# A change to a kernel

A Trainium2 kernel in raw Bass. Each change is traced through the code before it is run; then its result is given, and at the end why.

## The inputs

From the reference program:

~~~python
D_MODEL = 1024
BATCH = 1
SEQ = 512
DEPTH = 1
DEC_BATCH = 8
DEC_SEQ = 8
PAST_LEN = 4096
PAGE_SIZE = 128
RET_HEADS = 4
RET_DK = 128
RET_DV = 128
GLA_HEADS = 4
GLA_DK = 64
GLA_DV = 128
GLA_GATE_RANK = 16
GLA_GATE_NORM = 16.0
CHUNK = 64
ROPE_BASE = 10000.0
N_EXPERTS = 64
TOP_K = 8
N_GROUPS = 8
TOPK_GROUPS = 4
EXPERT_FF = 256
SHARED_FF = 256
ROUTED_SCALE = 2.5
MOE_BLOCK = 128
EPS = 1e-6
RET_QK_W = RET_HEADS * RET_DK
RET_V_W = RET_HEADS * RET_DV
GLA_QK_W = GLA_HEADS * GLA_DK
GLA_V_W = GLA_HEADS * GLA_DV
MIX_W = RET_V_W + GLA_V_W
IN_WIDTHS = (RET_QK_W, RET_QK_W, RET_V_W, RET_V_W,
             GLA_QK_W, GLA_QK_W, GLA_V_W, GLA_V_W, GLA_GATE_RANK)
IN_W = sum(IN_WIDTHS)
IN_SPLITS = tuple(int(s) for s in np.cumsum(IN_WIDTHS)[:-1])
kernel_name = "hybrid_retention_gla_moe_step"
_drawn_inputs = setup_inputs
def setup_inputs(seed: int = 0) -> dict:
    key = jax.random.key(seed)
    ks = jax.random.split(key, 32)
    f32 = jnp.float32
    def nrm(k, shape, scale):
        return jax.random.normal(k, shape, f32) * scale
    L = DEPTH
    D = D_MODEL
    return {
        "x_prompt": nrm(ks[0], (BATCH, SEQ, D), 1.0),
        "x_sample": nrm(ks[1], (DEC_BATCH, DEC_SEQ, D), 1.0),
        "state_ret": nrm(ks[2], (L, DEC_BATCH, RET_HEADS, RET_DK, RET_DV), 0.5),
        "state_gla": nrm(ks[3], (L, DEC_BATCH, GLA_HEADS, GLA_DK, GLA_DV), 1.0),
        "c_prompt": nrm(ks[4], (BATCH, D), 1.0),
        "c_sample": nrm(ks[5], (DEC_BATCH, D), 1.0),
        "w_ada": nrm(ks[6], (L, D, 6 * D), 0.2 * D ** -0.5),
        "b_ada": nrm(ks[7], (L, 6 * D), 0.02),
        "norm_pre_mix": 1.0 + nrm(ks[8], (L, D), 0.05),
        "norm_post_mix": 1.0 + nrm(ks[9], (L, D), 0.05),
        "norm_pre_ffn": 1.0 + nrm(ks[10], (L, D), 0.05),
        "norm_post_ffn": 1.0 + nrm(ks[11], (L, D), 0.05),
        "w_in": nrm(ks[12], (L, D, IN_W), D ** -0.5),
        "gla_gate_up": nrm(ks[13], (L, GLA_GATE_RANK, GLA_QK_W), GLA_GATE_RANK ** -0.5),
        "gla_gate_bias": nrm(ks[14], (L, GLA_QK_W), 0.1),
        "ret_norm_w": 1.0 + nrm(ks[15], (L, RET_HEADS, RET_DV), 0.05),
        "ret_norm_b": nrm(ks[16], (L, RET_HEADS, RET_DV), 0.02),
        "gla_norm_w": 1.0 + nrm(ks[17], (L, GLA_HEADS, GLA_DV), 0.05),
        "w_out": nrm(ks[18], (L, MIX_W, D), MIX_W ** -0.5),
        "w_router": nrm(ks[19], (L, D, N_EXPERTS), D ** -0.5),
        "router_bias": nrm(ks[20], (L, N_EXPERTS), 0.01),
        "w_exp_gate": nrm(ks[21], (L, N_EXPERTS, D, EXPERT_FF), D ** -0.5),
        "w_exp_up": nrm(ks[22], (L, N_EXPERTS, D, EXPERT_FF), D ** -0.5),
        "w_exp_down": nrm(ks[23], (L, N_EXPERTS, EXPERT_FF, D), EXPERT_FF ** -0.5),
        "w_sh_gate": nrm(ks[24], (L, D, SHARED_FF), D ** -0.5),
        "w_sh_up": nrm(ks[25], (L, D, SHARED_FF), D ** -0.5),
        "w_sh_down": nrm(ks[26], (L, SHARED_FF, D), SHARED_FF ** -0.5),
    }
def setup_inputs(seed=0):
    import zlib
    import numpy as np
    out = dict(_drawn_inputs(seed))
    spreads = {}
    factors = {'norm_post_mix': 6.328,
     'norm_pre_ffn': 2.808,
     'norm_post_ffn': 8.0,
     'ret_norm_w': 6.888,
     'ret_norm_b': 8.0,
     'gla_norm_w': 5.802}
    for name, (base, spread) in spreads.items():
        noise = np.random.default_rng([zlib.crc32(name.encode()), seed]).standard_normal(out[name].shape)
        drawn = base * np.exp(spread * noise) if base else spread * noise
        out[name] = jnp.asarray(drawn.astype(out[name].dtype))
    for name, factor in factors.items():
        out[name] = (out[name] * factor).astype(out[name].dtype)
    return out
~~~

## The kernel

This version passes the check below. Parts that the changes do not touch are left out, as marked.

~~~python
import concourse.bass as bass
from concourse import mybir
from concourse.alu_op_type import AluOpType as ALU
from contextlib import ExitStack
import numpy as np
F32 = mybir.dt.float32
F32R = mybir.dt.float32r
BF16 = mybir.dt.bfloat16
I32 = mybir.dt.int32
U32 = mybir.dt.uint32
ACT = mybir.ActivationFunctionType
AX = mybir.AxisListType
P = 128
D = 1024
KT = D // P
SEQ, SB, SS = 512, 8, 8
# ... lines 17 to 19 left out
NT = PT + 1
# ... lines 21 to 32 left out
IN_W = C_GA + RANK
# ... lines 34 to 39 left out
NCOND = 1 + SB
# ... lines 41 to 54 left out
PARTS = ((0, 4), (4, SPLIT))
# ... lines 56 to 138 left out
def hybrid_step(nc, x_prompt, x_sample, state_ret, state_gla, c_prompt, c_sample, w_ada, b_ada, norm_pre_mix,
# ... lines 140 to 143 left out
    with ctx:
# ... lines 145 to 151 left out
        GW = 300
        NG = IN_W // GW
# ... lines 154 to 191 left out
        cond = region(_consts["dret"][0] + D, D, rows=NCOND)
        NC1 = KT // 2
# ... lines 194 to 198 left out
        scale1 = region(_consts["dret_s"][0] + 3 * KT, KT, NCOND)
        shift1 = region(_consts["dret_s"][0] + 3 * KT + KT * NCOND, KT, NCOND)
# ... lines 201 to 206 left out
        condT = sb("condT", [P, KT, NCOND])
# ... lines 208 to 306 left out
        ps = ctx.enter_context(nc.psum_tensor("ps", [P, 8, 512], F32))
        xT_ps = ps[:, 4:6, :].rearrange("p b (q n) -> p (b q) n", n=XQ)[:, :, 0:T]
        s_const = sem("consts_in")
# ... lines 310 to 316 left out
        s_cTs = sem("condT_ready")
        s_mod = sem("mod_psum")
        s_mod_ev = sem("mod_rows_ready")
# ... lines 320 to 329 left out
        s_wlo = sem("w_in_low_ready")
# ... lines 331 to 340 left out
        s_v = sem("vector_step")
# ... lines 342 to 418 left out
        s_kept = sem("slot_info_kept_ready")
        s_idx = sem("gather_index_ready")
        s_xg = [sem("x_rows_in0"), sem("x_rows_in1")]
        s_xt = sem("xT_psum")
        s_xth = sem("xT_high_and_raw_ready")
        s_xtl = sem("xT_low_ready")
        s_ghi = sem("w_gate_up_high_ready")
        s_glo = sem("w_gate_up_low_ready")
        s_gu = sem("gate_up_psum")
        s_si = sem("silu_ready")
        s_act = sem("act_ready")
        s_at = sem("actT_psum")
        s_ath = sem("actT_high_ready")
        s_ate = sem("actT_low_ready")
        s_y = sem("y_psum")
        s_ya = sem("y_rows_ready")
        s_ys = [sem(f"y_rows_out{b}") for b in range(U)]
        s_tick = sem("rows_scattered")
        s_free = sem("y_rows_free")
        s_wt = sem("slot_weight_and_row_ready")
        s_pulse = sem("gpsimd_pulse")
        s_sq = sem("head_squares_ready")
        s_rowtile = sem("row_tile_changed")
        s_yb = [sem(f"rank_rows_in{t}") for t in range(NT)]
        s_add = sem("combined")
        s_q3 = sem("ffn_square_sum")
        s_r3 = sem("ffn_rstd")
        s_fin = sem("out_ready")
        s_out = sem("outputs_stored")
        GS_BANK, GO_BANK = (5, 0), (7, 1)
        D_BANK, END_BANK = 7, 1
        SY_BANK = (0, 2)
        SGU_BANK = (5, 3)
        RT_BANK = (4, 4, 4, 2, 4)
        SHT_BANK = (6, 7, 6, 6, 5)
        GKV_BANK = (6, 6, 6, 6, 6, 5, 5, 5)
        def gla_sample_out(h):
            return ps[h // 2 * NS:(h // 2 + 1) * NS, GO_BANK[h % 2], h * DV:(h + 1) * DV]
        block = ctx.enter_context(nc.Block())
        def tok_rows(a_prompt, a_sample, t):
            return a_prompt[0, t * P:(t + 1) * P, :] if t < PT else a_sample.rearrange("b s d -> (b s) d")
        def last_turn(eng):
            return eng.value_load(tab[0:1, 3, 0:1], min_val=-(-MIN_BLOCKS // U) - 1, max_val=-(-MAX_BLOCKS // U) - 1)
        @block.sync
        def _(sp):
            sp.dma_start(cond[0:1, :], c_prompt[:, :]).then_inc(s_cond, 16)
            sp.dma_start(cond[1:NCOND, :], c_sample[:, :]).then_inc(s_cond, 16)
            sp.dma_start(arena[:, 0:FIRST_W], consts[:, 0:FIRST_W]).then_inc(s_const, 16)
            def load_mod1(c):
# ... lines 468 to 479 stand in the diff
            load_mod1(2)
            sp.wait_ge(s_mod, 1)
            load_mod1(3)
            sp.wait_ge(s_wlo, 1)
            load_win(1)
# ... lines 485 to 496 stand in the diff
            sp.dma_start(s0_ret, state_ret[0].rearrange("b h d v -> d b h v")).then_inc(s_st, 16)
            for c in range(4):
                sp.dma_start(mod2_bias[c * CG:c * CG + 1], b_ada[0:1, 2 * D:6 * D].rearrange("a (g c n) -> a g c n", g=2, c=4)[:, :, c])\
                    .then_inc(s_rows, 16)
            for g, c, w in ((0, 0, norm_post_mix), (1, 0, norm_pre_ffn), (1, 2, norm_post_ffn)):
                for half in range(2):
                    sp.dma_start(mod2[(c + half) * CG:(c + half + 1) * CG, g], w[0:1, half * 512:half * 512 + 512].broadcast_to([CG, 512]))\
                        .then_inc(s_rows, 16)
            def load_mod2(i):
                if i >= 4:
                    sp.wait_ge(s_ada, i - 3)
                g, k = i // KT, i % KT
                sp.dma_start(w_mod2[i % 4].rearrange("p c n -> p (c n)"),
                             w_ada[0, k * P:(k + 1) * P, 2 * D + g * 2 * D:4 * D + g * 2 * D]).then_inc(s_wada[i % 4], 16)
            def store_mod2(g):
                sp.wait_ge(s_fold, NC1 + 1 + g)
                sp.dma_start(mod_rows[g * P:(g + 1) * P, :], mod2[:, g]).then_inc(s_mst, 16)
            mod_row = mod_rows.rearrange("(g c r) n -> g r c n", g=2, c=4)
            mod_all = mod_rows.rearrange("(c r) n -> r c n", c=8)
            def load_w_out(k, n, s):
                sp.dma_start(w_out_buf[:, k:k + n], w_out[0, k * P:(k + n) * P].rearrange("(k p) n -> p k n", p=P)).then_inc(s, 16)
            def store_ret_state(h):
                sp.wait_ge(s_rkve, 2 * h + 2)
                sp.dma_start(ret_s[0, :, h].rearrange("b d v -> d b v"), s0_ret[:, :, h, :]).then_inc(s_out, 16)
            load_mod2(0)
            load_mod2(1)
            for h in range(H):
                sp.dma_start(s0_gla[(h % 2) * GK:(h % 2 + 1) * GK, :, h // 2, :],
                             state_gla[0, :, h].rearrange("b d v -> d b v")).then_inc(s_rows, 16)
            store_ret_state(0)
            sp.wait_ge(s_ro, 2)
            sp.wait_ge(s_rso, 4)
            load_mod2(2)
            for h in range(1, H - 1):
                store_ret_state(h)
            sp.wait_ge(s_ro, H)
            sp.wait_ge(s_rso, 2 * H)
            load_mod2(3)
            sp.wait_ge(s_rste, 1)
            sp.dma_start(ret_p[0, 0].rearrange("h d v -> d h v"), ret_out).then_inc(s_st, 16)
            store_ret_state(H - 1)
            for n, w in enumerate((ret_norm_w, ret_norm_b, gla_norm_w)):
                sp.dma_start(head_w[:, n], w.rearrange("a h v -> a (h v)").broadcast_to([P, RET_W])).then_inc(s_small, 16)
            for i in range(4, 12):
                load_mod2(i)
            sp.wait_ge(s_st, 16 * 2)
            sp.wait_ge(s_gm, NT)
            load_w_out(6, 2, s_wout)
            store_mod2(0)
# ... lines 546 to 633 left out
            with sp.Fori(0, last) as i:
# ... lines 635 to 673 left out
        def _(g):
            steps = [0]
            def step(ins):
                steps[0] += 1
                ins.then_inc(s_g, 1)
                g.wait_ge(s_g, steps[0])
# ... lines 680 to 736 left out
            with g.Fori(1, last) as i:
                turn(i, False)
            turn(last, True)
            g.wait_ge(s_ys[U - 1], 16 * last + 16)
            g.sem_inc(s_tick, 1)
            for n, t in enumerate(LAST_ORDER):
                R = ROWS[t]
                g.wait_ge(s_q3, n + 1)
                inverse_root(rstd[0:R, 3, t:t + 1], ss[0:R, 3, t:t + 1], 1, D, s_r3)
        @block.scalar
        def _(a):
            steps = [0]
            def step(ins):
                steps[0] += 1
                ins.then_inc(s_a, 1)
                a.wait_ge(s_a, steps[0])
            def high_part(g, b):
                a.wait_ge(s_win, 16 * g + 16)
                if not (isinstance(g, int) and g < 2):
                    a.wait_ge(s_pj, g * NT - NT)
                a.activation(w_hi[b][:, :, :], w_in_buf, ACT.Copy).then_inc(s_whi, 1)
            a.sem_inc(s_pj_ev, PT)
            a.sem_inc(s_ya, 1)
            a.wait_ge(s_cond, 32)
            a.activation(cond, cond, ACT.Silu).then_inc(s_silu, 1)
            def square(t):
                R = ROWS[t]
                if t < 2:
                    a.wait_ge(s_x[t], 16)
                elif t < PT:
                    a.wait_ge(s_fx, 16)
                else:
                    a.wait_ge(s_rows, 32)
                if t:
                    a.wait_ge(s_ss, t)
                a.activation(square_junk[0:R], x_tile[t][0:R], ACT.Square, accum_out=ss[0:R, 0, t:t + 1]).then_inc(s_ss, 1)
            def xT_first_half(t):
                R = ROWS[t]
                a.wait_ge(s_tr, 2 * t + 1)
                a.activation(xT[:, 0:4, t * P:t * P + R], ps[:, 2 * (t % 2)].rearrange("p (k r) -> p k r", k=4)[:, :, 0:R],
                             ACT.Copy).then_inc(s_hT, 1)
            def mod1_rows(c):
                a.wait_ge(s_mod, c + 1)
                if c >= 2:
                    a.wait_ge(s_mod_T, c - 1)
                a.activation(mod1[c % 2], ps[:, 5 + c % 2], ACT.Copy).then_inc(s_mod_ev, 1)
            def hT_high_part(c):
                a.wait_ge(s_fold, c + 1)
                if c == 0:
                    a.wait_ge(s_hT, NT)
# ... lines 787 to 806 stand in the diff
                    a.activation(proj[0:ROWS[t], t, bass.ds(g * GW, GW)], ps[0:ROWS[t], t, 0:GW],
                                 ACT.Copy).then_inc(s_pj_ev, 1)
            high_part(1, 1)
            projected(0)
            with a.Fori(1, NG // 2) as i:
                for b in range(2):
                    high_part(i * 2 + b, b)
                    projected(i * 2 + (b - 1))
            projected(NG - 1)
            for t in range(NT):
                R = ROWS[t]
                for half in range(2):
                    a.wait_ge(s_rtr, 2 * t + half + 1)
                    a.activation(qkT[:, half:2 * H:2, t * P:t * P + R],
                                 ps[:, (2 * t + half) % 4].rearrange("p (k r) -> p k r", k=4)[:, :, 0:R],
                                 ACT.Copy).then_inc(s_qkT, 1)
            def decays(t):
                R = ROWS[t]
                a.wait_ge(s_gx, t + 1)
                if t:
                    a.wait_ge(s_gm, t)
                e, d, end = ex[0:R], ps[0:R, D_BANK], ps[:, END_BANK]
                a.activation(e[:, 0], d[:, 0:GK_W], ACT.Exp).then_inc(s_gxe, 1)
                a.activation(e[:, 1], d[:, 0:GK_W], ACT.Exp, scale=-1.0).then_inc(s_gxe, 1)
                a.activation(e[:, 2], d[:, GK_W:2 * GK_W], ACT.Exp).then_inc(s_gxe, 1)
                a.activation(e[:, 3], end[0:R, 0:GK_W], ACT.Exp).then_inc(s_gxe, 1)
                nc_, to = (2, dec[:, :, 2 * t:2 * t + 2]) if t < PT else (SB, dec_s)
                a.activation(to, end[:, GK_W:GK_W + nc_ * HP].rearrange("p (h c) -> p h c", h=HP), ACT.Exp).then_inc(s_gxe, 1)
            a.wait_ge(s_ze, 3)
            parts = ((softplus[:, 0:PT], z_buf[:, 0:PT]), (softplus[0:NS, PT], z_buf[0:NS, PT]))
            for to, z in parts:
                step(a.activation(to, z, ACT.Abs))
            for to, z in parts:
                step(a.activation(to, to, ACT.Exp, scale=-1.0))
            for to, z in parts:
                a.activation(to, to, ACT.Ln, bias=1.0).then_inc(s_l, 1)
            for h in range(H):
                if h:
                    decays(2 * h - 2)
                a.wait_ge(s_ro, h + 1)
                a.activation(proj[:, 0:PT, C_RQ + h * DV:C_RQ + (h + 1) * DV],
                             ps[:, 6].rearrange("p (t v) -> p t v", t=PT), ACT.Copy).then_inc(s_roe, 1)
                if 0 < h < H - 1:
                    decays(2 * h - 1)
            a.wait_ge(s_rst, 1)
            a.activation(ret_out, ps[:, 0].rearrange("p (h v) -> p h v", h=H), ACT.Copy).then_inc(s_rste, 1)
            def gla_T(t):
                R = ROWS[t]
                for n in range(2):
# ... lines 856 to 865 left out
            def heads_scaled(t):
                a.wait_ge(s_nr, t + 1)
                for n, at in enumerate((C_RQ, C_GO)):
                    for h in range(H):
                        cols = slice(at + h * DV, at + (h + 1) * DV)
# ... lines 871 to 985 left out
            def gate_up_high(j, b, part, turns):
# ... lines 987 to 989 left out
                ks = slice(*PARTS[part])
                a.activation(gu_hi[b % RING][:, :, ks], w_gu[b % U][:, :, ks], ACT.Copy).then_inc(s_ghi, 1)
# ... lines 992 to 1020 left out
                for b in range(U):
                    if not is_last or b + 1 < U:
                        silu(i * U + (b + 1), b + 1)
                    if not is_last or b + 2 < U:
                        x_high(i * U + (b + 2), b + 2)
                        gate_up_high(i * U + (b + 2), b + 2, 1, i + ((b + 2) // U + 1))
                    if not is_last or b + 1 < U:
                        down_high(i * U + (b + 1), b + 1, i + ((b + 1) // U + 1))
                        act_T_high(i * U + (b + 1), b + 1)
                    a.wait_ge(s_y, i * U + (b + 1))
                    a.wait_ge(s_wt, i * (2 * U) + (2 * b + 2))
                    a.wait_ge(s_free, i * U + (b + 1))
                    a.activation(y_rows[0:T, b % 2].rearrange("p (c n) -> p c n", c=2), ps[0:T, 2:4], ACT.Copy,
                                 scale=slot_w[0:T, b:b + 1]).then_inc(s_ya, 1)
                    if not is_last or b + 3 < U:
                        gate_up_high(i * U + (b + 3), b + 3, 0, i + ((b + 3) // U + 1))
            last = last_turn(a)
            with a.Fori(0, last) as i:
                turn(i, False)
            turn(last, True)
            for n, t in enumerate(LAST_ORDER):
                R = ROWS[t]
                a.wait_ge(s_add, 2 * NT + n + 1)
                a.activation(sq2[0:R], ranks_high[t][0:R, 0], ACT.Square, accum_out=ss[0:R, 3, t:t + 1]).then_inc(s_q3, 1)
                a.wait_ge(s_q3, n + 1)
        @block.vector
        def _(v):
            steps = [0]
            def step(ins):
                steps[0] += 1
                ins.then_inc(s_v, 1)
                v.wait_ge(s_v, steps[0])
            def mark(ins, s, k):
                ins.then_inc(s, 1)
                v.wait_ge(s, k)
            def x_scaled(t):
                R = ROWS[t]
                v.wait_ge(s_rs, t + 1)
                v.tensor_scalar(x_tile[t][0:R], x_tile[t][0:R], rstd[0:R, 0, t:t + 1], None, ALU.mult).then_inc(s_h, 1)
            def xT_second_half(t):
                R = ROWS[t]
                v.wait_ge(s_tr, 2 * t + 2)
                v.tensor_copy(xT[:, 4:8, t * P:t * P + R],
                              ps[:, 2 * (t % 2) + 1].rearrange("p (k r) -> p k r", k=4)[:, :, 0:R]).then_inc(s_hTl, 1)
            def mod1_fold(c):
                ks = slice(2 * c, 2 * c + 2)
                cols = ps[:, 7, P + c * 4 * NCOND:P + (c + 1) * 4 * NCOND].rearrange("p (a k c) -> p a k c", a=2, k=2)
                def wide(n):
                    return first_rows[:, n, ks].unsqueeze(2).broadcast_to([P, 2, NCOND])
                v.wait_ge(s_mod_T, c + 1)
# ... lines 1071 to 1084 stand in the diff
                h4 = h.rearrange("p k (b s) -> p k b s", b=SB)
                by_token = [a[:, ks, 1:NCOND].unsqueeze(3).broadcast_to([P, 2, SB, SS]) for a in (scale1, shift1)]
                step(v.tensor_tensor(h4, h4, by_token[0], ALU.mult))
                step(v.tensor_tensor(h4, h4, by_token[1], ALU.add))
                step(v.tensor_copy(hT_sample[:, ks, 0:NS], h))
                v.tensor_tensor(hT_sample[:, ks, NS:2 * NS], h, hT_sample[:, ks, 0:NS].bitcast(F32), ALU.subtract).then_inc(s_hTl, 1)
            def low_part(g, b):
                v.wait_ge(s_whi, g + 1)
                v.tensor_tensor(w_lo[b][:, :, :], w_in_buf, w_hi[b][:, :, :].bitcast(F32), ALU.subtract).then_inc(s_wlo, 1)
            def sample_projected(g):
                v.wait_ge(s_pj, g * NT + NT)
                to = proj[0:NS, PT, bass.ds(g * GW, GW)]
                v.tensor_copy(to, ps[0:NS, PT, 0:GW]).then_inc(s_pjh, 1)
                v.wait_ge(s_pjh, g + 1)
                v.tensor_tensor(to, to, ps[NS:2 * NS, PT, 0:GW], ALU.add).then_inc(s_pjs, 1)
            v.sem_inc(s_pjs, 1)
# ... lines 1101 to 1107 stand in the diff
                xT_second_half(t - 2)
                x_scaled(t)
            xT_second_half(PT - 1)
            xT_second_half(PT)
# ... lines 1112 to 1122 stand in the diff
                first, last = slice(0, 2 * CG), slice(2 * CG, P)
                step(v.scalar_tensor_tensor(out=mod2[first, g], in0=ps[first, MOD2_BANK], scalar=float(g), in1=mod2[first, g], op0=ALU.add, op1=ALU.mult))
                if g == 0:
                    mark(v.tensor_copy(mod2[last, g], ps[last, MOD2_BANK]), s_fold, NC1 + 1)
                else:
                    mark(v.scalar_tensor_tensor(out=mod2[last, g], in0=ps[last, MOD2_BANK], scalar=0.0, in1=mod2[last, g], op0=ALU.add, op1=ALU.mult), s_fold, NC1 + 2)
            def rotate(t):
                R = ROWS[t]
                qk = proj[0:R, t, 0:2 * RET_W].rearrange("p (h c d) -> p h c d", h=2 * H, c=2)
                lo, hi = qk[:, :, 0], qk[:, :, 1]
                c = K("cos", R)[:, t * 64:(t + 1) * 64].unsqueeze(1).broadcast_to([R, 2 * H, 64])
                s = K("sin", R)[:, t * 64:(t + 1) * 64].unsqueeze(1).broadcast_to([R, 2 * H, 64])
                r4 = [rot[0:R, n].rearrange("p (h d) -> p h d", h=2 * H) for n in range(4)]
                for n, (x, f) in enumerate(((lo, c), (hi, s), (lo, s), (hi, c))):
                    step(v.tensor_tensor(r4[n], x, f, ALU.mult))
                step(v.tensor_tensor(lo, r4[0], r4[1], ALU.subtract))
                mark(v.tensor_tensor(hi, r4[2], r4[3], ALU.add), s_rot, t + 1)
            with v.Fori(0, 2) as i:
# ... lines 1141 to 1146 stand in the diff
                if g - 6 < NT:
                    v.wait_ge(s_pj_ev, (1 + (2 * RET_W - 1) // GW + 1) * PT)
                    v.wait_ge(s_pjs, 1 + (2 * RET_W - 1) // GW + 1)
                    rotate(g - 6)
            for g in range(NG - 2, NG):
                sample_projected(g)
            v.wait_ge(s_pj_ev, (NG + 1) * PT)
            v.wait_ge(s_pjs, NG + 1)
            v.wait_ge(s_small, 16 * 4)
            for t in range(NT):
                R = ROWS[t]
                v.wait_ge(s_rtr, 2 * t + 2)
                kk = proj[0:R, t, C_RK:C_RK + RET_W].rearrange("p (h d) -> p h d", h=H)
                kp = K("kpow", R)[:, t * H:(t + 1) * H].unsqueeze(2).broadcast_to([R, H, DK])
                mark(v.tensor_tensor(kk, kk, kp, ALU.mult), s_ks, t + 1)
            v.wait_ge(s_gat, 1)
            step(v.tensor_copy(gaT[:, 0:SEQ], ps[0:RANK, 7, 0:SEQ]))
            mark(v.tensor_copy(gaT[:, SEQ:N], ps[0:RANK, 6, 0:NS]), s_gate, 1)
            def gate_logits():
                bias = gate_bias[:, :].unsqueeze(1).broadcast_to([P, 2, GK_W])
                for n in range(2):
                    v.wait_ge(s_z, n + 1)
                    v.tensor_tensor(z_buf[:, 2 * n:2 * n + 2], ps[:, 6 + n].rearrange("p (t k) -> p t k", t=2), bias, ALU.add).then_inc(s_ze, 1)
                v.wait_ge(s_z, 3)
                v.tensor_tensor(z_buf[0:NS, PT], ps[0:NS, END_BANK, 0:GK_W], gate_bias[0:NS, :], ALU.add).then_inc(s_ze, 1)
            def log_gates():
                v.wait_ge(s_l, 2)
                for part in ((slice(0, P), slice(0, PT)), (slice(0, NS), PT)):
                    v.scalar_tensor_tensor(out=ls_buf[part], in0=z_buf[part], scalar=0.0, in1=softplus[part],
                                           op0=ALU.min, op1=ALU.subtract).then_inc(s_ls, 1)
            def gate_qk(t):
                R = ROWS[t]
                v.wait_ge(s_gxe, 5 * (t + 1))
                q, k = proj[0:R, t, C_GQ:C_GQ + GK_W], proj[0:R, t, C_GK:C_GK + GK_W]
                sc = GK ** -0.5
                step(v.scalar_tensor_tensor(out=gated[t][0:R, 0], in0=q, scalar=sc, in1=ex[0:R, 2], op0=ALU.mult, op1=ALU.mult))
                step(v.tensor_tensor(gated[t][0:R, 1], k, ex[0:R, 3], ALU.mult))
                step(v.scalar_tensor_tensor(out=q, in0=q, scalar=sc, in1=ex[0:R, 0], op0=ALU.mult, op1=ALU.mult))
                mark(v.tensor_tensor(k, k, ex[0:R, 1], ALU.mult), s_gm, t + 1)
            for h in range(H):
                for J in range(PT):
                    n = SEQ - J * P
                    v.wait_ge(s_sc, PT * h + J + 1)
                    if J == 0 and h >= 2:
                        v.wait_ge(s_ro, h - 1)
                    mark(v.tensor_tensor(pr[:, h % 2, PR_OFF[J]:PR_OFF[J] + n], ps[:, 4 + J % 2, 0:n],
                                         K("dret")[:, h * SEQ:h * SEQ + n], ALU.mult), s_p, PT * h + J + 1)
                if h == 0:
                    gate_logits()
# ... lines 1196 to 1256 left out
            def state_step(i):
                h, half = i // 2, i % 2
                rows, hp = slice((h % 2) * GK, (h % 2 + 1) * GK), h // 2
# ... lines 1260 to 1315 left out
            def residual(t):
# ... lines 1317 to 1326 left out
                else:
                    for half in range(2):
                        c = slice(half * 512, half * 512 + 512)
# ... lines 1330 to 1345 left out
            def shared_act(t):
                R = ROWS[t]
                v.wait_ge(s_ssi, t + 1)
                up = slice(0, P) if t < PT else slice(NS, 2 * NS)
# ... lines 1350 to 1471 left out
            def gate_up_low(j, b, part):
                v.wait_ge(s_ghi, j * 2 + (part + 1))
                ks = slice(*PARTS[part])
                v.tensor_tensor(gu_lo[b % U][:, :, ks], w_gu[b % U][:, :, ks], gu_hi[b % RING][:, :, ks].bitcast(F32),
# ... lines 1476 to 1516 left out
                        row_and_weight(i * U + (b + 1), (b + 1) % U)
                    if not is_last or b + AHEAD < U:
                        slot_info(i * U + (b + AHEAD), (b + AHEAD) % U)
                    if not is_last or b + 3 < U:
                        gate_up_low(i * U + (b + 3), b + 3, 0)
                    if is_last:
                        for t in ((), (0,), (1, 2), (3, 4))[b]:
                            low_ranks(t)
            def low_ranks(t):
                R, y = ROWS[t], ranks_low[t][0:ROWS[t]]
                v.wait_ge(s_yb[t], 16)
                step(v.tensor_tensor(y[:, 0:2], y[:, 0:2], y[:, 2:4], ALU.add))
                mark(v.tensor_tensor(ffn_sum[t][0:R], y[:, 0], y[:, 1], ALU.add), s_add, t + 1)
            def middle_ranks(t, done):
                R, y, to = ROWS[t], ranks_mid[t][0:ROWS[t]], ffn_sum[t][0:ROWS[t]]
                step(v.tensor_tensor(to, to, shared[0:R, t], ALU.add))
                v.wait_ge(s_yb[t], 32)
                step(v.tensor_tensor(y[:, 0], y[:, 0], y[:, 1], ALU.add))
                mark(v.tensor_tensor(to, to, y[:, 0], ALU.add), s_add, done)
            def high_ranks(n, t):
                R, y = ROWS[t], ranks_high[t][0:ROWS[t]]
                v.wait_ge(s_yb[t], 48)
                step(v.tensor_tensor(y[:, 0], y[:, 0], y[:, 1], ALU.add))
                mark(v.tensor_tensor(y[:, 0], y[:, 0], ffn_sum[t][0:R], ALU.add), s_add, 2 * NT + n + 1)
            def normalised(n, t):
                R, y = ROWS[t], ranks_high[t][0:ROWS[t]]
                v.wait_ge(s_r3, n + 1)
                step(v.scalar_tensor_tensor(out=y[:, 1], in0=y[:, 0], scalar=rstd[0:R, 3, t:t + 1], in1=bcg2[t // PT][0:R],
                                            op0=ALU.mult, op1=ALU.mult))
                v.wait_ge(s_fx, 48)
                mark(v.tensor_tensor(y[:, 1], y[:, 1], x1[0:R, t], ALU.add), s_fin, n + 1)
            last = last_turn(v)
            with v.Fori(0, last) as i:
                turn(i, False)
            turn(last, True)
            v.wait_ge(s_bcg, 16 * (SB + 1 + SB + 2))
            for n, t in enumerate(LAST_ORDER):
                middle_ranks(t, NT + n + 1)
            high_ranks(0, LAST_ORDER[0])
            for n, t in enumerate(LAST_ORDER):
                if n + 1 < NT:
                    high_ranks(n + 1, LAST_ORDER[n + 1])
                normalised(n, t)
        @block.tensor
        def _(pe):
            pe.wait_ge(s_const, 16)
            pe.wait_ge(s_silu, 1)
            for k in range(KT):
                o = pe.transpose(ps[:, 7, k * NCOND:(k + 1) * NCOND], cond[:, k * P:(k + 1) * P], ident[0:NCOND, 0:NCOND])
            o.then_inc(s_cT, 1)
# ... lines 1567 to 1574 stand in the diff
                    pe.wait_ge(s_mod_ev, c - 1)
                for k in range(KT):
                    q = k % 4
                    o = pe.matmul(ps[q * CG:(q + 1) * CG, 5 + c % 2], condT_wide[:, k, :], w_mod1[c % 3][:, k], start=(k < 4), stop=(k >= 4))
                o.then_inc(s_mod, 1)
            def mod1_columns(c):
                pe.wait_ge(s_mod_ev, c + 1)
                for m in range(4):
                    at = P + (c * 4 + m) * NCOND
                    o = pe.matmul(ps[:, 7, at:at + NCOND], mod1[c % 2][:, m * P:(m + 1) * P], K("sum4")[:, 0:NCOND], start=True, stop=True)
                o.then_inc(s_mod_T, 1)
            def transpose_rows(src, t, banks, done, free, ahead, base=0):
                R = ROWS[t]
                for half in range(2):
                    n = 2 * t + half
                    if n >= ahead:
                        pe.wait_ge(free, base + n - ahead + 1)
                    for k in range(4):
                        kk = 4 * half + k
                        o = pe.transpose(ps[:, banks + n % ahead, k * P:k * P + R], src(kk), ident[0:R, 0:R])
                    o.then_inc(done, 1)
            def x_tile_transposed(t):
                R = ROWS[t]
                pe.wait_ge(s_h, t + 1)
                for half in range(2):
                    if t >= 2:
                        pe.wait_ge((s_hT, s_hTl)[half], t - 1)
                    for k in range(4):
# ... lines 1603 to 1610 stand in the diff
                        cols = slice(t * P, (t + 1) * P)
                        for n, (x, w) in enumerate(((hT_hi, w_hi[0]), (hT_hi, w_lo[0]), (hT_lo, w_hi[0]))):
                            o = pe.matmul(ps[:, t, 0:GW], x[:, k, cols], w[:, k], start=(k == 0 and n == 0), stop=(k == KT - 1 and n == 2))
                        if k == KT - 1:
                            o.then_inc(s_pj, 1)
# ... lines 1616 to 1622 stand in the diff
                    pe.wait_ge(s_pjs, g + 1)
                    for k in range(KT):
                        for n, w in enumerate((w_hi[b], w_lo[b])):
                            o = pe.matmul(ps[:, t, 0:GW], hT_sample[:, k], w[:, k], start=(k == 0 and n == 0), stop=(k == KT - 1 and n == 1))
                    o.then_inc(s_pj, 1)
                    return
                pe.wait_ge(s_pj_ev, g * PT + (t + 1))
                cols = slice(t * P, t * P + ROWS[t])
                for k in range(KT):
                    for n, (x, w) in enumerate(((hT_hi, w_hi[b]), (hT_hi, w_lo[b]), (hT_lo, w_hi[b]))):
# ... lines 1633 to 1657 stand in the diff
            with pe.Fori(1, NG // 2) as i:
                for b in range(2):
                    pe.wait_ge(s_wlo, 2 * i + b + 1)
                    for t in range(NT):
                        project(2 * i + b, b, t)
            mod_pieces = [0]
            def mod_piece():
                i = mod_pieces[0]
                mod_pieces[0] += 1
                g, k = i // KT, i % KT
                pe.wait_ge(s_wada[i % 4], 16 * (i // 4 + 2))
                if i == KT:
                    pe.wait_ge(s_fold, NC1 + 1)
                for c in range(4):
                    o = pe.matmul(ps[c * CG:c * CG + NCOND, MOD2_BANK], condT[:, k, :], w_mod2[i % 4][:, c], start=(k == 0), stop=False)
                o.then_inc(s_ada, 1)
                if k == KT - 1:
                    pe.wait_ge(s_rows, 16 * (12 + H))
                    for c in range(4):
                        o = pe.matmul(ps[c * CG:c * CG + NCOND, MOD2_BANK], K("selp")[c * CG:c * CG + 1, 0:NCOND], mod2_bias[c * CG:c * CG + 1, g],
                                      start=False, stop=True)
                    o.then_inc(s_mod, 1)
            pe.wait_ge(s_const, 32)
            pe.wait_ge(s_pj_ev, (NG + 1) * PT)
            pe.wait_ge(s_pjs, NG + 1)
            for t in range(NT):
                pe.wait_ge(s_rot, t + 1)
                transpose_rows(lambda k: proj[0:ROWS[t], t, k * P:(k + 1) * P], t, 0, s_rtr, s_qkT, 4)
            for t in range(NT):
                bank, at = (7, t * P) if t < PT else (6, 0)
                o = pe.transpose(ps[0:RANK, bank, at:at + ROWS[t]], proj[0:ROWS[t], t, C_GA:C_GA + RANK], ident[0:ROWS[t], 0:ROWS[t]])
            o.then_inc(s_gat, 1)
            pe.wait_ge(s_qkT, 2 * NT)
            pe.wait_ge(s_ks, NT)
            def gate_products():
                pe.wait_ge(s_gate, 1)
                for t in range(NT):
                    bank, at = (6 + t // 2, t % 2 * GK_W) if t < PT else (END_BANK, 0)
                    o = pe.matmul(ps[0:ROWS[t], bank, at:at + GK_W], gaT[:, t * P:t * P + ROWS[t]], gate_up[:, :], start=True, stop=True)
                    if t % 2 or t == PT:
                        o.then_inc(s_z, 1)
            def decay_products(t):
                R = ROWS[t]
                sfx = "" if t < PT else "_s"
                if t:
                    pe.wait_ge(s_gxe, 5 * t)
                else:
                    pe.wait_ge(s_ls, 2)
                d, end, ls = ps[0:R, D_BANK], ps[:, END_BANK], ls_buf[0:R, t]
# ... lines 1707 to 1714 left out
            for h in range(H):
# ... lines 1716 to 1757 left out
                for half in range(2):
                    if half and 0 < h < H - 1:
                        decay_products(2 * h - 1)
                    if h == H - 1:
                        idle_products(2, 5, 512)
# ... lines 1763 to 1766 left out
            idle_products(2, 5, 512)
# ... lines 1768 to 1788 left out
            for t in range(NT):
# ... lines 1790 to 1794 left out
                for h in range(H):
                    rows, hp = slice((h % 2) * GK, (h % 2 + 1) * GK), h // 2
                    o = pe.matmul(ps[0:R, GS_BANK[h % 2], h * P:h * P + R], glT[rows, 1, hp, 0:R], glT[rows, 0, hp, 0:R], start=True, stop=True)
                o.then_inc(s_gs, 1)
                if t < PT:
                    if t:
                        pe.wait_ge(s_sg, 2 * t)
                    for c in range(2):
                        crow = slice(c * CH, (c + 1) * CH)
# ... lines 1804 to 1827 left out
                if t == PT:
# ... lines 1829 to 1832 left out
                    for b in range(SB):
                        for h in range(H):
                            rows, hp = slice((h % 2) * GK, (h % 2 + 1) * GK), h // 2
# ... lines 1836 to 1839 left out
                for h in range(H):
                    rows, hp = slice((h % 2) * GK, (h % 2 + 1) * GK), h // 2
# ... lines 1842 to 1853 left out
            def out_half(t, half):
                if half == 0:
                    pe.wait_ge(s_mte, 2 * t + 2)
                    if t == 1:
                        pe.wait_ge(s_fold, NC1 + 2)
# ... lines 1859 to 2074 left out
            with pe.Fori(0, last) as i:
# ... lines 2076 to 2107 left out
~~~

## The check

Each version is built for the chip and then run in the instruction-level simulator with its race detector on. The run must end, and the outputs must be finite and agree with the reference within bounds. A version can fail by a data race, a semaphore race, a deadlock, NaN or inf, wrong values, a read of memory that it has not written, or a refusal by the build. The simulator fills memory that was never written with NaN and refuses most reads of bytes that still belong to an earlier tile.

## Change 1, to the kernel above

~~~diff
--- before.py
+++ after.py
@@ -468,12 +468,12 @@
                 sp.dma_start(w_mod1[c % 3].rearrange("p k n -> p (k n)"), w_ada_first[c]).then_inc(s_wada[c], 16)
             def load_win(g):
                 sp.dma_start(w_in_buf, win[:, :, bass.ds(g * GW, GW)]).then_inc(s_win, 16)
+            load_mod1(0)
             for t in range(2):
                 sp.dma_start(x_tile[t], tok_rows(x_prompt, x_sample, t)).then_inc(s_x[t], 16)
             sp.dma_start(x_pair, x_prompt[0, 2 * P:4 * P, :].rearrange("(t p) d -> p t d", p=P)).then_inc(s_fx, 16)
             sp.dma_start(x_tile[PT][0:NS], tok_rows(x_prompt, x_sample, PT)).then_inc(s_rows, 16)
             sp.dma_start(first_rows.rearrange("p a k -> p (a k)"), norm_pre_mix[:, :]).then_inc(s_rows, 16)
-            load_mod1(0)
             win = w_in[0].rearrange("(k p) n -> p k n", p=P)
             load_win(0)
             load_mod1(1)
@@ -485,12 +485,14 @@
             sp.wait_ge(s_ss, NT)
             sp.wait_ge(s_hT, NT + KT)
             sp.wait_ge(s_hTl, NT + 2 * NC1)
+            sp.wait_ge(s_wlo, 2)
+            load_win(2)
             sp.dma_start(arena[:, FIRST_W:CONST_W], consts[:, FIRST_W:CONST_W]).then_inc(s_const, 16)
             sp.dma_start(gate_up[:, :], gla_gate_up[0]).then_inc(s_small, 16)
             sp.dma_start(gate_bias[:, :], gla_gate_bias[0:1, :].broadcast_to([P, GK_W])).then_inc(s_small, 16)
             sp.dma_start(w_router_buf[:, :, :], w_router[0].rearrange("(p k) e -> p k e", k=KT)).then_inc(s_small, 16)
             sp.dma_start(r_bias[:, :], router_bias[0:1, :].broadcast_to([P, E])).then_inc(s_small, 16)
-            with sp.Fori(2, NG) as g:
+            with sp.Fori(3, NG) as g:
                 sp.wait_ge(s_wlo, g)
                 load_win(g)
             sp.wait_ge(s_pj, NG * NT)
@@ -787,20 +789,22 @@
                     a.wait_ge(s_hTl, NT)
                 for k in (2 * c, 2 * c + 1):
                     a.activation(hT_hi[:, k, 0:SEQ], xT[:, k, 0:SEQ], ACT.Identity, scale=scale1[:, k, 0:1], bias=shift1[:, k, 0:1]).then_inc(s_hT, 1)
+            mod1_rows(0)
             square(0)
             square(1)
+            xT_first_half(0)
             square(2)
-            xT_first_half(0)
             square(3)
             xT_first_half(1)
             square(4)
             for t in range(2, NT):
                 xT_first_half(t)
             for c in range(NC1):
-                mod1_rows(c)
-                hT_high_part(c)
                 if c == 0:
                     high_part(0, 0)
+                else:
+                    mod1_rows(c)
+                hT_high_part(c)
             def projected(g):
                 for t in range(PT):
                     a.wait_ge(s_pj, g * NT + (t + 1))
@@ -1071,14 +1075,15 @@
                 step(v.tensor_tensor(scale1[:, ks], cols[:, 1], wide(1), ALU.add))
                 step(v.tensor_tensor(shift1[:, ks], cols[:, 0], wide(0), ALU.add))
                 mark(v.scalar_tensor_tensor(out=scale1[:, ks], in0=scale1[:, ks], scalar=1.0, in1=wide(2), op0=ALU.add, op1=ALU.mult), s_fold, c + 1)
-            def hT_low_part(c):
-                ks = slice(2 * c, 2 * c + 2)
+            def hT_whole_part(c):
                 if c == 0:
                     v.wait_ge(s_hT, NT)
                     v.wait_ge(s_hTl, NT)
                 for k in (2 * c, 2 * c + 1):
                     o = v.tensor_scalar(hT_full[:, k], xT[:, k, 0:SEQ], scale1[:, k, 0:1], shift1[:, k, 0:1], ALU.mult, ALU.add)
                 step(o)
+            def hT_low_part(c):
+                ks = slice(2 * c, 2 * c + 2)
                 v.wait_ge(s_hT, NT + 2 * c + 2)
                 v.tensor_tensor(hT_lo[:, ks], hT_full[:, ks], hT_hi[:, ks, 0:SEQ].bitcast(F32), ALU.subtract).then_inc(s_hTl, 1)
                 h = xT[:, ks, SEQ:N]
@@ -1101,7 +1106,7 @@
             step(v.memset(condT_wide, 0.0))
             v.wait_ge(s_cT, 1)
             v.tensor_copy(condT_wide[:, :, 0:NCOND], ps[:, 7, 0:KT * NCOND].rearrange("p (k c) -> p k c", k=KT)).then_inc(s_cTs, 1)
-            step(v.tensor_copy(condT[:, :, :], ps[:, 7, 0:KT * NCOND].rearrange("p (k c) -> p k c", k=KT)))
+            v.tensor_copy(condT[:, :, :], ps[:, 7, 0:KT * NCOND].rearrange("p (k c) -> p k c", k=KT)).then_inc(s_cTs, 1)
             x_scaled(0)
             x_scaled(1)
             for t in range(2, NT):
@@ -1112,11 +1117,11 @@
             v.wait_ge(s_rows, 32)
             for c in range(NC1):
                 mod1_fold(c)
-                hT_low_part(c)
+                hT_whole_part(c)
                 if c == 0:
                     low_part(0, 0)
+                hT_low_part(c)
             low_part(1, 1)
-            v.wait_ge(s_const, 32)
             def mod_fold(g):
                 v.wait_ge(s_mod, NC1 + g + 1)
                 v.wait_ge(s_rows, 16 * (12 + H))
@@ -1141,6 +1146,7 @@
                 for b in range(2):
                     sample_projected(i * 2 + b)
                     low_part(i * 2 + (b + 2), b)
+            v.wait_ge(s_const, 32)
             for g in range(6, NG):
                 sample_projected(g - 2)
                 low_part(g, g % 2)
@@ -1567,8 +1573,8 @@
             def idle_products(n, bank, width=FIRST_W):
                 for _ in range(n):
                     pe.matmul(ps[:, bank, 0:width], ident, arena[:, 0:width], start=True, stop=True)
-            idle_products(5, 6)
-            pe.wait_ge(s_cTs, 1)
+            idle_products(4, 6)
+            pe.wait_ge(s_cTs, 2)
             def mod1_product(c):
                 pe.wait_ge(s_wada[c], 16)
                 if c >= 2:
@@ -1603,8 +1609,8 @@
                         kk = 4 * half + k
                         o = pe.transpose(ps[:, 2 * (t % 2) + half, k * P:k * P + R], x_tile[t][0:R, kk * P:(kk + 1) * P], ident[0:R, 0:R])
                     o.then_inc(s_tr, 1)
-            def project_first(c):
-                for k in (2 * c, 2 * c + 1):
+            def project_first(c, ks):
+                for k in ks:
                     pe.wait_ge(s_hT, NT + 2 * c + 2)
                     pe.wait_ge(s_hTl, NT + 2 * c + 1)
                     for t in range(PT):
@@ -1616,7 +1622,7 @@
                     pe.wait_ge(s_hTl, NT + 2 * c + 2)
                     for n, w in enumerate((w_hi[0], w_lo[0])):
                         o = pe.matmul(ps[:, PT, 0:GW], hT_sample[:, k], w[:, k], start=(k == 0 and n == 0), stop=(k == KT - 1 and n == 1))
-                if c == NC1 - 1:
+                if k == KT - 1:
                     o.then_inc(s_pj, 1)
             def project(g, b, t):
                 if t == PT:
@@ -1633,25 +1639,26 @@
                         o = pe.matmul(ps[0:ROWS[t], t, 0:GW], x[:, k, cols], w[:, k],
                                       start=(k == 0 and n == 0), stop=(k == KT - 1 and n == 2))
                 o.then_inc(s_pj, 1)
-            for t in range(NT):
-                x_tile_transposed(t)
-                if t < 2:
-                    idle_products((2, 5)[t], 6)
             mod1_product(0)
             idle_products(1, 6)
             mod1_columns(0)
-            idle_products(8, 6)
+            for t in range(NT):
+                idle_products((2, 2, 4, 1, 1)[t], 6)
+                x_tile_transposed(t)
+            idle_products(6, 6)
+            pe.wait_ge(s_wlo, 1)
+            project_first(0, (0,))
             mod1_product(1)
-            pe.wait_ge(s_wlo, 1)
+            project_first(0, (1,))
             mod1_columns(1)
-            project_first(0)
             mod1_product(2)
+            project_first(1, (2,))
             mod1_columns(2)
-            project_first(1)
             mod1_product(3)
+            project_first(1, (3,))
             mod1_columns(3)
-            project_first(2)
-            project_first(3)
+            project_first(2, (4, 5))
+            project_first(3, (6, 7))
             pe.wait_ge(s_wlo, 2)
             for t in range(NT):
                 project(1, 1, t)
~~~

### Trace

1. The diff, hunk by hunk.
- SP: `load_mod1(0)` moves ahead of the x loads (`w_mod1[0]`, `s_wada[0]`).
- SP: `wait_ge(s_wlo, 2)` and `load_win(2)` are peeled ahead of the second constants load; `Fori(3, NG)` (`w_in_buf`, `s_win`, `s_const`).
- ACT: `mod1_rows(0)` comes first (bank 5, `mod1[0]`, `s_mod`, `s_mod_ev`); `xT_first_half(0)` precedes `square(2)`; `high_part(0, 0)` precedes `hT_high_part(0)`.
- DVE: `hT_low_part` is split into `hT_whole_part` and `hT_low_part`.
- DVE: the `condT` copy increments `s_cTs` instead of `s_v`.
- DVE: `low_part(0, 0)` sits between the two halves; `wait_ge(s_const, 32)` is removed here.
- DVE: that wait returns before the `range(6, NG)` loop.
- PE: four idle products on bank 6; `wait_ge(s_cTs, 2)`.
- PE: `project_first(c, ks)`; `s_pj` increments at `k == KT - 1`.
- PE: `mod1_product(0)` and `mod1_columns(0)` precede the x transposes; products and projections are interleaved anew (banks 0 to 7).

2. Constants. KT = 8, NC1 = 4, PT = 4, NT = 5, NCOND = 9, IN_W = 2048 + 512 + 1024 + 16 = 3600, NG = 12.

3. Bank 7 at the start. `mod1_columns(0)` writes `ps[:, 7, 128:164]`, and both DVE copies read `ps[:, 7, 0:72]`. The Trainium skill, PSUM — Partial Sum Buffer, states that two engines collide on one bank and quadrant even at disjoint columns. `s_cTs` reaches 2 only when both copies have completed, and PE waits for 2 before `mod1_product(0)`. That wait closes it. Only the value 2 is waited on, so no partial count is ambiguous. `condT` is read in `mod_piece`, behind the same wait.

4. Bank 7 later. Is `mod1_columns(c+1)` ordered after the PSUM reads of `mod1_fold(c)`? `mod1_columns(1)` follows `project_first(0, (0,))`, which waits `s_hT >= 7`; increments 6 and 7 come from `hT_high_part(0)`, behind `wait_ge(s_fold, 1)`. The `s_fold` mark follows two `step` waits on the reads of `cols`. `mod1_columns(2)` follows `project_first(1, (2,))` (`s_hT >= 9`, `s_fold >= 2`), and `mod1_columns(3)` follows `project_first(1, (3,))`.
That last one needs care: `project_first(1, ...)` waits only `s_hT >= 9` and `s_hTl >= 8`, then 9, which cover `mod1_fold(1)`. `mod1_fold(2)` reads `ps[:, 7, 200:236]` and is a different matter.

5. `mod1_columns(3)` against `mod1_fold(2)`. PE order: `mod1_columns(2)` (`s_mod_T` = 3), `mod1_product(3)`, `project_first(1, (3,))`, `mod1_columns(3)` writing `ps[:, 7, 236:272]`. The direct wait is `s_mod_ev >= 4`, raised by `mod1_rows(3)`. On ACT, `mod1_rows(3)` stands after `hT_high_part(2)`, whose first line is `a.wait_ge(s_fold, 3)`. So `mod1_fold(2)` has finished both reads before `s_mod_ev` can reach 4. Closed through ACT; the same chain also covers c = 1 and 2.

6. Bank 6. Idle products write it up to `idle_products(6, 6)`; `mod1_product(1)` writes it afterwards in PE order, and `mod1_rows(1)` reads it behind `s_mod >= 2`, incremented on the matmul itself. The Trainium skill, TensorE: Matmul & The Clock Gate, states that matmuls start and end in program order. `mod1_product(3)` overwrites bank 6 behind `s_mod_ev >= 2`; `mod1_product(2)` overwrites bank 5 behind `s_mod_ev >= 1`. No idle product follows `mod1_product(1)` in this stretch.

7. Accumulation. The groups of `project_first` are in banks 0 to 4 with `start=(k == 0 and n == 0)`; the interleaved starts hit banks 5, 6, 7 only. k runs 0,1,2,3,4,5,6,7 once each. `s_pj` gets 4 increments for the prompt tiles and one at k = 7 for the sample: 5 = NT, matching `high_part(2)` waiting `2*5 - 5 = 5`. Banks 0 to 3 are free of evacuating readers, since `s_hT >= 7` and `s_hTl >= 6` exceed NT.

8. Deadlock at the start. ACT `mod1_rows(0)` needs `s_mod >= 1`: `s_wada[0]`, issued by SP without a wait, and `s_cTs = 2`, which needs only `s_cT`. PE `mod1_columns(0)` needs `s_mod_ev >= 1`, met. `xT_first_half(0)` needs `s_tr >= 1`, hence `s_h >= 1`, hence `s_rs >= 1`. The producer of `s_rs` is left out. `x_scaled(1)` needs `s_rs >= 2`, fed by squares 0 and 1, both ahead of `xT_first_half(0)`. The printed waits show no cycle; whether `s_rs` for tile 0 is batched with tile 2 cannot be read.

9. Deadlock in the middle. ACT `high_part(0, 0)` needs `s_win >= 16`; then `hT_high_part(0)` needs `s_fold >= 1`. DVE: fold 0, whole 0, `low_part(0, 0)` (`s_whi >= 1`), low 0 (`s_hT >= 7`), raising `s_hTl` to 6, 7. PE: `s_wlo >= 1`, k = 0, product 1, k = 1, columns 1 after `mod1_rows(1)`. Product 2 needs `s_wada[2]`; k = 2 needs `s_hT >= 9`, `s_hTl >= 9`, from fold 1 (`s_mod_T >= 2`, met). `mod1_rows(2)` needs `s_mod >= 3`, `s_mod_T >= 1`. `load_mod1(3)` into `w_mod1[0]` waits `s_mod >= 1`. k = 4 needs `s_hT >= 11`, from fold 2; k = 6 needs 13, from fold 3. Every wait is reachable.

10. SP. `s_wlo >= 2` comes from `low_part(1, 1)`, which needs `s_whi >= 2`, hence `s_win >= 32` from `load_win(1)`, already issued. Both readers of `w_in_buf` for g = 1 are done at `s_wlo = 2`. The loop runs g = 3 to 11 with `s_wlo >= g`; only one load is in flight on `s_win`. DVE's old `s_const` wait stood before `low_part(2)`, after `low_part(1, 1)`, and now stands later still; no cycle either way.

11. The later constants load and the moved wait. The load writes `arena[:, FIRST_W:CONST_W]`, under which `cond`, `scale1` and `shift1` lie; it is still behind `s_ss >= 5`, `s_hT >= 13`, `s_hTl >= 13`. In the `Fori(0, 2)` body DVE touches `proj`, bank 4, `w_lo`, `w_in_buf`, `w_hi`, no `K(...)`. `rotate` reads `cos` and `sin` after the restored `wait_ge(s_const, 32)`. The first 16 were awaited by PE long before this load issues.

12. Aliasing under the new order. `mod1[0]` is now written early and read by `mod1_columns(0)` behind `s_mod_ev`; `w_hi[0]` is written before `hT_high_part(0)`, after all squares and the `xT` copies on ACT; `w_lo[0]` follows `hT_whole_part(0)`, whose waits `s_hT >= 5`, `s_hTl >= 5` imply all x transposes are done. The placements of `mod1`, `w_mod1`, `w_hi`, `x_tile` and `square_junk` are left out, so an overlap cannot be tested. `hT_full` is guarded by `step(o)` before `hT_low_part` reads it.

13. Weighing. The printed lines close every bank, count and wait. The riskiest new access is `mod1_columns(0)` writing bank 7 soon after the `condT` copy, closed by `pe.wait_ge(s_cTs, 2)`; next is `mod1_columns(3)`, closed by `a.wait_ge(s_fold, c + 1)`. The remaining risks are a wait cycle through `s_rs` and an overlap of arena regions in omitted lines, which could show as a data race, a refused read or wrong values. The forecast is a pass.

Verdict before the run: it passes the check (chance of passing: 66 in 100).

### Result

The version passed the check. It also gave the right result on a Trainium2 chip.

## Why change 1 passed

A near version failed with a data race:

~~~text
PsumBankConflict: PSUM bank conflict (core 0): PE WRITE(ps) and the earlier DVE READ(ps) both use PSUM bank 7, partitions 0-31, and nothing orders them: the earlier instruction is DVE instruction #3 and engine PE is only synchronized with DVE instructions through #2.
Prior Instruction I-1634 : DVE TensorCopy out=[dt.float32@condT_set:[[72, 128], [1, 72]]] in=[dt.float32@ps_set+3584:[[4096, 128], [1, 72]]]  update:S[vector_step]++1
[cut]
~~~

From that version to this one:

~~~diff
--- before.py
+++ after.py
@@ -1107,5 +1107,5 @@
             v.wait_ge(s_cT, 1)
             v.tensor_copy(condT_wide[:, :, 0:NCOND], ps[:, 7, 0:KT * NCOND].rearrange("p (k c) -> p k c", k=KT)).then_inc(s_cTs, 1)
-            step(v.tensor_copy(condT[:, :, :], ps[:, 7, 0:KT * NCOND].rearrange("p (k c) -> p k c", k=KT)))
+            v.tensor_copy(condT[:, :, :], ps[:, 7, 0:KT * NCOND].rearrange("p (k c) -> p k c", k=KT)).then_inc(s_cTs, 1)
             x_scaled(0)
             x_scaled(1)
@@ -1575,5 +1575,5 @@
                     pe.matmul(ps[:, bank, 0:width], ident, arena[:, 0:width], start=True, stop=True)
             idle_products(4, 6)
-            pe.wait_ge(s_cTs, 1)
+            pe.wait_ge(s_cTs, 2)
             def mod1_product(c):
                 pe.wait_ge(s_wada[c], 16)
~~~

The change moves `mod1_product(0)` and `mod1_columns(0)` ahead of the x transposes, so PE writes `ps[:, 7, 128:164]` soon after the two DVE copies of `ps[:, 7, 0:72]`. The deciding rule stands in the Trainium skill, PSUM — Partial Sum Buffer: two engines on one bank and quadrant collide even at disjoint columns. The message applies the same rule.

In the near version only the `condT_wide` copy increments `s_cTs`, and PE waits for 1. The `condT` copy, I-1634, is DVE instruction #3 (memset, first copy, second copy) and updates only `vector_step`, on which no printed PE line waits. So PE is synchronized through #2 only, as the message says. The PE write is not named; it is likely the first matmul of `mod1_columns(0)`, the next PE write to bank 7 in program order.

The kernel before the change has the same two lines. There `x_tile_transposed(0)` came first and waited for `s_h >= 1`, raised by `x_scaled(0)`, which DVE issues only after the `step` wait on the `condT` copy. The reorder removes that cover. `.then_inc(s_cTs, 1)` on the second copy with `pe.wait_ge(s_cTs, 2)` replaces it: the value 2 needs both copies complete. The near version on a chip: not run.

The trace in hindsight. Step 3 decided it: it paired `mod1_columns(0)` with both copies out of bank 7 and closed the pair with `pe.wait_ge(s_cTs, 2)`, the line the near version lacks. Steps 8 and 12 rested on left-out lines and said so: the producer of `s_rs`, and the placements of `mod1`, `w_mod1`, `w_hi`, `x_tile` and `square_junk`. The pass settles both doubts for the check: no wait cycle through `s_rs`, and no race reported on those regions. Step 11 took the position of `cond`, `scale1` and `shift1` under the second constants load from offsets that are not printed.

To carry over. When a matmul into a PSUM bank is moved earlier in the PE program, list every earlier DVE or ACT read or write of that bank, disjoint columns included, and check that waits still ahead of the matmul cover the last of them on each engine. A wait that covered it only indirectly may now stand behind the moved matmul.
